# A change to a kernel

A Trainium2 kernel in raw Bass. Each change is traced through the code before it is run; then its result is given, and at the end why.

## The inputs

From the reference program:

~~~python
D_MODEL = 1024
BATCH = 1
SEQ = 2048
DEPTH = 1
MIX_WIDTH = D_MODEL
RET_WIDTH = MIX_WIDTH // 2
CONV_WIDTH = MIX_WIDTH - RET_WIDTH
RET_HEADS = 4
RET_HEAD_DIM = RET_WIDTH // RET_HEADS
CHUNK = 128
CONV_KERNEL = 31
MEM_LEN = 256
XATTN_HEADS = 4
XATTN_HEAD_DIM = D_MODEL // XATTN_HEADS
D_FF = 4 * D_MODEL
ROPE_THETA = 10000.0
EPS = 1e-6
IN_COLS = 4 * RET_WIDTH + 2 * CONV_WIDTH
kernel_name = "hybrid_retention_conformer_xattn_block"
_drawn_inputs = setup_inputs
def setup_inputs(seed: int = 0) -> dict:
    key = jax.random.key(seed)
    ks = jax.random.split(key, 24)
    f32 = jnp.float32
    def nrm(k, shape, scale):
        return jax.random.normal(k, shape, f32) * scale
    def gain(k, shape):
        return 1.0 + 0.05 * jax.random.normal(k, shape, f32)
    g0 = 1.0 - 2.0 ** (-5.0 - np.arange(RET_HEADS, dtype=np.float32))
    base_logit = jnp.asarray(np.log(g0) - np.log1p(-g0), f32)
    return {
        "x": jax.random.normal(ks[0], (BATCH, SEQ, D_MODEL), f32),
        "mem": jax.random.normal(ks[1], (BATCH, MEM_LEN, D_MODEL), f32),
        "positions": jnp.broadcast_to(jnp.arange(SEQ, dtype=jnp.int32), (BATCH, SEQ)),
        "mix_norm_w": gain(ks[2], (DEPTH, D_MODEL)),
        "w_in": nrm(ks[3], (DEPTH, D_MODEL, IN_COLS), D_MODEL ** -0.5),
        "ret_decay_f": base_logit[None] + 0.1 * jax.random.normal(ks[4], (DEPTH, RET_HEADS), f32),
        "ret_decay_b": base_logit[None] + 0.1 * jax.random.normal(ks[5], (DEPTH, RET_HEADS), f32),
        "ret_gn_w": gain(ks[6], (DEPTH, RET_WIDTH)),
        "ret_gn_b": nrm(ks[7], (DEPTH, RET_WIDTH), 0.02),
        "conv_w": nrm(ks[8], (DEPTH, CONV_KERNEL, 1, CONV_WIDTH), CONV_KERNEL ** -0.5),
        "conv_b": nrm(ks[9], (DEPTH, CONV_WIDTH), 0.02),
        "conv_ln_w": gain(ks[10], (DEPTH, CONV_WIDTH)),
        "conv_ln_b": nrm(ks[11], (DEPTH, CONV_WIDTH), 0.02),
        "w_out": nrm(ks[12], (DEPTH, MIX_WIDTH, D_MODEL), MIX_WIDTH ** -0.5),
        "xattn_norm_w": gain(ks[13], (DEPTH, D_MODEL)),
        "mem_norm_w": gain(ks[14], (DEPTH, D_MODEL)),
        "w_xq": nrm(ks[15], (DEPTH, D_MODEL, D_MODEL), D_MODEL ** -0.5),
        "w_xkv": nrm(ks[16], (DEPTH, D_MODEL, 2 * D_MODEL), D_MODEL ** -0.5),
        "w_xo": nrm(ks[17], (DEPTH, D_MODEL, D_MODEL), D_MODEL ** -0.5),
        "mlp_norm_w": gain(ks[18], (DEPTH, D_MODEL)),
        "w_ff1": nrm(ks[19], (DEPTH, D_MODEL, D_FF), D_MODEL ** -0.5),
        "w_ff2": nrm(ks[20], (DEPTH, D_FF, D_MODEL), D_FF ** -0.5),
        "final_norm_w": gain(ks[21], (D_MODEL,)),
    }
def setup_inputs(seed=0):
    import zlib
    import numpy as np
    out = dict(_drawn_inputs(seed))
    spreads = {}
    factors = {'ret_gn_w': 2.829,
     'ret_gn_b': 7.245,
     'conv_b': 3.812,
     'conv_ln_b': 6.903,
     'xattn_norm_w': 8.0,
     'mem_norm_w': 8.0,
     'mlp_norm_w': 6.601}
    for name, (base, spread) in spreads.items():
        noise = np.random.default_rng([zlib.crc32(name.encode()), seed]).standard_normal(out[name].shape)
        drawn = base * np.exp(spread * noise) if base else spread * noise
        out[name] = __import__('jax').numpy.asarray(drawn.astype(out[name].dtype))
    for name, factor in factors.items():
        out[name] = (out[name] * factor).astype(out[name].dtype)
    return out
~~~

## The kernel

This version passes the check below. Parts that the changes do not touch are left out, as marked.

~~~python
from contextlib import ExitStack
import numpy as np
import concourse.bass as bass
from concourse import mybir
F32 = mybir.dt.float32
F32R = mybir.dt.float32r
I32 = mybir.dt.int32
ALU = mybir.AluOpType
ACT = mybir.ActivationFunctionType
AX = mybir.AxisListType
P = 128
ROPE_THETA = 10000.0
# ... lines 13 to 15 left out
def build(nc, x, mem, positions, mix_norm_w, w_in, ret_decay_f, ret_decay_b, ret_gn_w, ret_gn_b,
          conv_w, conv_b, conv_ln_w, conv_ln_b, w_out, xattn_norm_w, mem_norm_w,
          w_xq, w_xkv, w_xo, mlp_norm_w, w_ff1, w_ff2, final_norm_w, rope_freq, out):
    S, D = x.shape[1], x.shape[2]
    M = mem.shape[1]
    KT = D // P
    NC = 512
    NS = S // NC
    HALF = S // 2
    NH = HALF // NC
    R = ret_gn_w.shape[1]
    CW = conv_b.shape[1]
    CT = CW // P
# ... lines 29 to 35 left out
    FF = w_ff1.shape[2]
    FG = FF // D
# ... lines 38 to 48 left out
    SLOT = {"b": 0, "V0": 1, "a": 1, "V1": 0, "q": 0, "O0": 1, "k": 1, "O1": 0, "v": 0, "K0": 1, "Q0": 1, "g": 1, "K1": 0, "Q1": 0}
    NTH = {name: [m for m in SLOT if SLOT[m] == s].index(name) for name, s in SLOT.items()}
    FILLS = 7
    SPLIT = {name: i for i, name in enumerate(m for m in SLOT if m[0] != "Q")}
    BP = len(SPLIT)
    PB = GP // 4
    G_HALF0 = HEADS * GP
    G_XO = NH * KT
    G_FF = G_XO + NH * KT
    G_PER_HALF = G_FF + FG * 2 * NH * KT
    J_HALF0 = HEADS * BP
    J_FF = KT
    J_PER_HALF = J_FF + FG * 2 * KT
    H_XO, H_FF = 16, 32
    H_PER_HALF = H_FF + FG * 16
    Q_PER_HALF = 48
    S_FIRST = ((0, 0), (0, 1), (1, 0), (1, 1))
    N_FIRST = ((0, 0), (1, 0), (0, 1), (1, 1))
# ... lines 67 to 73 left out
    with es:
        def sem(name):
            return es.enter_context(nc.semaphore(name))
        def alloc(stack, name, shape, dt):
            return stack.enter_context(nc.sbuf_tensor(name, shape, dt))
        ident = alloc(es, "ident", [P, P], F32)
        mean_mat = alloc(es, "mean_mat", [P, P], F32)
        sel = alloc(es, "sel", [P, P], F32)
        vec = alloc(es, "vec", [P, 60], F32)
        taps = alloc(es, "taps", [P, TAPS * CT], F32)
        cols = alloc(es, "cols", [P, 8], F32)
        eps, freq, half_pi, io_c = cols[:, 0:1], cols[:, 1:2], cols[:, 2:3], cols[:, 3:5]
# ... lines 86 to 91 left out
        rt, rtx, nrt = (alloc(es, n, [P, 8], F32) for n in ("rt", "rtx", "nrt"))
# ... lines 93 to 98 left out
        V_MIX, V_MEM, V_XN, V_MLP, V_FIN, V_CB, V_LNW, V_LNB, V_GNW, V_GNB = 0, 8, 16, 24, 32, 40, 44, 48, 52, 56
        ps = es.enter_context(nc.psum_tensor("ps", [P, 8, NC], F32))
# ... lines 101 to 154 left out
        with ExitStack() as s3:
# ... lines 156 to 159 left out
            bhi, ahi, alo = (b3(n, (P, KT, NH, NC), F32R) for n in ("bhi", "ahi", "alo"))
            with ExitStack() as over:
                zfin = b3("zfin", (P, KT, NH, NC), F32, over)
            blo = b3("blo", (P, KT, NH, NC), F32R)
            res = b3("res", (P, KT, NH, NC))
# ... lines 165 to 167 left out
            rows = b3("rows", (P, 2, D))
            rstd = b3("rstd", (P, NH, NC))
            sq = b3("sq", (P, 2, NC))
            ssq = b3("ssq", (P, NH, NC))
# ... lines 172 to 184 left out
        mm_done = sem("mm_done")
        bank_free = sem("bank_free")
# ... lines 187 to 200 left out
        def released(eng, g):
            eng.wait_ge(bank_free, g + 1 + G0)
# ... lines 203 to 205 left out
        def wait_alone(eng, which, value):
            eng.wait_ge(which, value)
            eng.sem_inc(passed, 1)
# ... lines 209 to 216 left out
        block = es.enter_context(nc.Block())
# ... lines 218 to 231 left out
            sem(n) for n in ("c_me", "c_cen", "c_sq", "c_va", "c_std", "c_rc", "c_dg", "c_bc", "c_mul", "c_out", "c_st"))
        y_in = [sem(f"y_in{k}") for k in range(KT)]
        xs_in = [sem("xs_in0"), sem("xs_in1")]
        xr_mm, xr_cp = sem("xr_mm"), sem("xr_cp")
        ysp_hi, ysp_lo = sem("ysp_hi"), sem("ysp_lo")
        hi_done, lo_done, z_up = sem("hi_done"), sem("lo_done"), sem("z_up")
        sq_done, ss_zero, ss_done = sem("sq_done"), sem("ss_zero"), sem("ss_done")
        n_mm, n_sq, n_rc = sem("n_mm"), sem("n_sq"), sem("n_rc")
        tok_rc = sem("tok_rc")
        qk_in = [sem("qk_in0"), sem("qk_in1")]
# ... lines 242 to 248 stand in the diff
            def load_weights(j, slot, src):
                sp.wait_ge(w_ready, j + 1)
                sp.dma_start(wraw[:, slot, :, :], src.rearrange("(k p) m -> p k m", p=P)).then_inc(w_full[slot], 16)
            def load_x(n):
                for t in range(4):
                    at = n * NC + t * P
                    sp.dma_start(xt[:, n % 2, t, :], x[0, at:at + P, :]).then_inc(x_in[n % 2][t], 16)
            load_x(0)
            def columns(slot, src):
                sp.dma_start(wraw[:, slot, :, :], src.rearrange("(k p) m -> p k m", p=P)).then_inc(w_full[slot], 16)
# ... lines 259 to 262 left out
            def in_cols(c, name):
                return w_in[0, :, bass.ds((c + COL[name]) * P, P)]
            def first_values(c):
                columns(1, w_xkv[0, :, bass.ds((KT + 2 * c) * P, P)])
            def proj_loads(c):
# ... lines 268 to 270 left out
                columns(0, w_xkv[0, :, bass.ds((KT + 2 * c + 1) * P, P)])
# ... lines 272 to 274 left out
                rows_of(1, w_xo[0, bass.ds(2 * c * P, P), :])
# ... lines 276 to 278 left out
                rows_of(0, w_xo[0, bass.ds((2 * c + 1) * P, P), :])
# ... lines 280 to 282 left out
                columns(1, w_xkv[0, :, bass.ds(2 * c * P, P)])
                split_of(c, "K0")
                columns(1, w_xq[0, :, bass.ds(2 * c * P, P)])
                split_of(c, "v")
                columns(0, w_xkv[0, :, bass.ds((2 * c + 1) * P, P)])
                sp.wait_ge(mm_done, GP * c + GI["T0"] + 2)
                columns(1, in_cols(c, "g"))
                split_of(c, "K1")
                columns(0, w_xq[0, :, bass.ds((2 * c + 1) * P, P)])
# ... lines 292 to 305 left out
            with sp.Fori(1, HEADS) as c:
                sp.wait_ge(mm_done, GP * (c - 1) + GI["T1"] + 2)
# ... lines 308 to 336 left out
            sp.wait_ge(mm_done, GP * (HEADS - 1) + GI["K1"] + 1)
# ... lines 338 to 340 left out
            sp.wait_ge(mm_done, G_HALF0)
# ... lines 342 to 389 left out
            for h in range(2):
                J = J_HALF0 + J_PER_HALF * h
# ... lines 392 to 403 left out
                G = G_HALF0 + G_PER_HALF * h
# ... lines 405 to 440 left out
        def _(pool):
# ... lines 442 to 453 left out
            def split_weights(j, full, slot, used, which=mm_done):
                pool.wait_ge(w_full[slot], full)
                if used is not None:
                    wait_alone(pool, which, used)
                pool.tensor_scalar(whi[:, slot, :, :], wraw[:, slot, :, :], 1.0, 0.0, ALU.mult, ALU.add).then_inc(w_hi, 1)
                pool.wait_ge(w_hi, j + 1)
                pool.tensor_tensor(wlo[:, slot, :, :], wraw[:, slot, :, :], whi[:, slot, :, :],
                                   ALU.subtract).then_inc(w_ready, 1)
# ... lines 462 to 496 left out
            def decayed_q(h):
# ... lines 498 to 500 left out
                for dst, xi in ((q_f, xi_f), (q_b, xi_b)):
                    pool.tensor_tensor(dst[:, :].rearrange("p (c q) -> p c q", q=P),
                                       q_rot_b[:, :].rearrange("p (c q) -> p c q", q=P),
                                       xi[:, bass.ds(h, 1), :].to_broadcast([P, CH, P]), ALU.mult).then_inc(p_qf, 1)
            def gated(h):
                for j, i in enumerate(TURNS[h]):
# ... lines 507 to 509 left out
                    dst = y_stage[:, HEADS - 1, i, :] if h == HEADS - 1 and i < NH else y_b[:, i, :]
                    pool.tensor_tensor(dst, y_b[:, i, :], gb[:, i * NC:(i + 1) * NC], ALU.mult).then_inc(y_out, 1)
            pool.tensor_tensor(cen_mat[:, :], ident[:, :], mean_mat[:, :], ALU.subtract).then_inc(iot, 1)
            pool.wait_ge(l_tab, 32)
            swapped_k(0)
            pool.wait_ge(mm_done, G_HALF0)
            pool.wait_ge(bank_free, G_HALF0 + G0)
# ... lines 517 to 532 left out
            for h in range(HEADS):
# ... lines 534 to 538 left out
                    decayed_q(h + 1)
                if h + 2 < HEADS:
                    straight_k(h + 2)
                    swapped_k(h + 2)
                elif h + 2 == HEADS:
                    for s in range(2):
                        split_weights(J_HALF0 + s, 16 * FILLS * HEADS + 16, s, G_HALF0)
            gated(HEADS - 1)
            leave_phase(pool)
            for h in range(2):
# ... lines 549 to 555 stand in the diff
                    with pool.Fori(0, KT // 2) as i:
                        for s in range(2):
                            split_weights(J + J_FF + 16 * g + 2 * i + s, L + 16 * 4 + 128 * g + 16 * i, s,
                                          G + G_FF + 32 * g + 4 * i + 2 * s - 2)
                    with pool.Fori(0, KT // 2) as i:
                        for s in range(2):
                            split_weights(J + J_FF + 16 * g + KT + 2 * i + s, L + 16 * 4 + 128 * g + 64 + 16 * i, s,
                                          G + G_FF + 32 * g + 16 + 4 * i + 2 * s - 2)
        @block.tensor
        def _(pe):
            def gemm(bank, slot, hi, lo, n, before=None, order=range(KT), block=None, whi=whi, wlo=wlo):
                o = ps[:, bank, 0:n]
                if block is not None:
                    pe.wait_ge(w_hi, block + 1)
                for k in order:
                    if before is not None:
                        before(k)
                    nc.tensor.matmul(o, whi[:, slot, k, :], hi(k), start=(k == order[0]), stop=False)
                    nc.tensor.matmul(o, whi[:, slot, k, :], lo(k), start=False, stop=False)
                if block is not None:
                    pe.wait_ge(w_ready, block + 3)
                for k in order:
                    last = nc.tensor.matmul(o, wlo[:, slot, k, :], hi(k), start=False, stop=(k == order[-1]))
                last.then_inc(mm_done, 1)
            def bank_ready(g):
                pe.wait_ge(bank_free, g + 1)
            pe.wait_ge(consts, 10)
            pe.wait_ge(vec_in, 16 * 11)
            pe.transpose(ps[:, 4, 0:60], vrow[0:60, :], ident[0:60, 0:60]).then_inc(vec_mm, 1)
            pe.transpose(ps[:, 5, 0:TAPS * CT], trow[0:TAPS * CT, :],
                         ident[0:TAPS * CT, 0:TAPS * CT]).then_inc(vec_mm, 1)
            pe.wait_ge(vec_ok, 2)
            def turn_x(n, at, scaled):
                pe.wait_ge(x_sc, scaled)
                for k in range(KT):
                    if at + k >= 4:
                        pe.wait_ge(xt_free, at + k - 3)
                    for t in range(4):
                        tr = pe.transpose(ps[:, 4 + k % 4, t * P:(t + 1) * P], xt[:, n % 2, t, k * P:(k + 1) * P], ident[:, :])
                    tr.then_inc(xt_mm, 1)
            def turn_mem():
                pe.wait_ge(x_sc, 10)
                for k in range(KT):
                    pe.wait_ge(xt_free, 2 * KT + k - 3)
                    for t in range(2):
                        tr = pe.transpose(ps[:, 4 + k % 4, t * P:(t + 1) * P], memt[:, t, k * P:(k + 1) * P], ident[:, :])
# ... lines 602 to 604 left out
            def projections(c):
# ... lines 606 to 608 left out
                def columns(name, n):
                    g = GI[f"{name}{n}"]
                    bank_taken(g)
                    gemm(g % 4, SLOT[name], lambda k: xhi[:, k, n, :], lambda k: xlo[:, k, n, :], NC,
                         block=BP * c + SPLIT[name] if n == 0 else None)
# ... lines 614 to 617 left out
                def values_out(r):
                    slot, first, last = SLOT[f"O{r}"], r == 0, r == 1
# ... lines 620 to 635 left out
                def query_rows(r):
                    slot, g = SLOT[f"Q{r}"], GI[f"T{r}"]
                    pe.wait_ge(w_full[slot], 16 * FILLS * c + 16 * NTH[f"Q{r}"] + 16)
                    for half in range(2):
# ... lines 640 to 642 left out
                        tr.then_inc(mm_done, 1)
                def keys_in(r):
                    slot, first, last = SLOT[f"Q{r}"], r == 0, r == 1
# ... lines 646 to 688 left out
            def value_tokens(h):
                pe.wait_ge(l_v, 16 * h + 16)
                pe.wait_ge(iot, 1)
                for j in range(4):
# ... lines 693 to 698 left out
                    for c in range(4):
                        cc = 4 * j + c
                        last = pe.matmul(ps[:, token_bank(h, j, 0), c * P:(c + 1) * P], vb[:, cc * P:(cc + 1) * P], cen_mat[:, :],
                                         start=True, stop=True)
                    last.then_inc(vt_mm, 1)
            def key_tokens(h):
                pe.wait_ge(k_rot, h + 1)
                for j in range(4):
                    if h and j >= 2:
                        pe.wait_ge(kt_ev, 4 * h + j - 1)
                    for c in range(4):
                        cc = 4 * j + c
                        last = pe.transpose(ps[:, token_bank(h, j, 4), c * P:(c + 1) * P], k_rot_b[:, cc * P:(cc + 1) * P], ident[:, :])
                    last.then_inc(kt_mm, 1)
            def chunk_states(h):
                pe.wait_ge(v2, 2 * h + 1)
                pe.wait_ge(kt_ev, 4 * h + 4)
                for i in range(4):
# ... lines 717 to 720 left out
                    for c in range(4):
                        cc = 4 * i + c
                        last = pe.matmul(ps[:, i, c * P:(c + 1) * P], k_tok[:, cc, :], v_f[:, cc, :], start=True, stop=True)
                    last.then_inc(kvf_mm, 1)
                pe.wait_ge(v2, 2 * h + 2)
                for j, i in enumerate(DOWN):
                    if h:
                        pe.wait_ge(y_aff, 4 * (h - 1) + j + 1)
                    for c in range(4):
                        cc = 4 * i + c
                        last = pe.matmul(ps[:, 4 + i, c * P:(c + 1) * P], k_tok[:, cc, :], v_b[:, cc, :], start=True, stop=True)
                    last.then_inc(kvb_mm, 1)
            def scores_in(h):
                pe.wait_ge(q_rot, h + 1)
                pe.wait_ge(f_scan, 15 * h + 15)
                for i in DOWN:
                    for c in range(4):
                        cc = 4 * i + c
                        last = pe.matmul(ps[:, i, c * P:(c + 1) * P], k_rot_b[:, cc * P:(cc + 1) * P],
                                         q_rot_b[:, cc * P:(cc + 1) * P], start=True, stop=True)
                    last.then_inc(s_mm, 1)
            def retained(h, j):
# ... lines 743 to 746 left out
                for c in range(4):
# ... lines 748 to 751 left out
                    last = pe.matmul(o, q_b[:, cc * P:(cc + 1) * P], st_b[:, cc, :], start=False, stop=True)
                last.then_inc(y_mm, 1)
            def conv_means(h):
                pe.wait_ge(c_in[h % 2], 16 * (h // 2) + 16)
                for c in range(CT):
                    last = pe.matmul(ps[:, 3, :], mean_mat[:, :], cvs[h % 2][:, c, :], start=(c == 0), stop=(c == CT - 1))
                last.then_inc(c_me, 1)
            def conv_vars(h):
                for c in range(CT):
                    pe.wait_ge(c_sq, CT * h + c + 1)
                    for t in range(4):
                        last = pe.matmul(ps[:, 2, t:t + 1], cv_w[:, c % 2, t * P:(t + 1) * P], mean_mat[:, 0:1],
# ... lines 764 to 769 left out
            def turn_back(h):
                for j, i in enumerate(TURNS[h]):
                    pe.wait_ge(y_nrm, 4 * h + j + 1)
                    for c in range(4):
                        last = pe.transpose(ps[:, 4 + i, c * P:(c + 1) * P], yn[:, 4 * i + c, :], ident[:, :])
# ... lines 775 to 822 left out
            def stats(h, count, first):
                pe.wait_ge(ss_done, 2 + count)
                if first is not None:
                    first()
                for n in range(NH):
                    pe.matmul(ps[:, 4 + n, :], mean_mat[:, :], ssq[:, n, :], start=True, stop=True).then_inc(n_mm, 1)
            for h in range(2):
                G = G_HALF0 + G_PER_HALF * h
                J = J_HALF0 + J_PER_HALF * h
# ... lines 832 to 862 left out
                def scores(U):
# ... lines 864 to 873 left out
                    for t in range(2):
                        o = ps[:, 4 + U % 2, t * M:(t + 1) * M]
                        tt = 2 * (u % 2) + t
                        for k in range(KT):
# ... lines 878 to 882 left out
                            last = pe.matmul(o, b, high[:, k * M:(k + 1) * M], start=False, stop=(k == KT - 1))
                    last.then_inc(sc_mm, 1)
                def turn_probs(U):
                    pe.wait_ge(p_nrm, 2 * (16 * h + U) + 2)
                    pe.wait_ge(pt_lo, 16 * h + U + 1)
                    for m in range(2):
                        for t in range(2):
                            last = pe.transpose(ps[:, 6 + U % 2, (2 * m + t) * P:(2 * m + t + 1) * P],
                                                pr[:, U % 2, t, m * P:(m + 1) * P], ident[:, :])
                    last.then_inc(pt_mm, 1)
                def token_sums():
                    pe.wait_ge(ss_done, 2 + Q_PER_HALF * h + 16)
                    pe.wait_ge(xr_cp, 16 * h + 16)
                    for n in range(NH):
                        for t in range(4):
                            last = pe.matmul(ps[:, 7, 4 * n + t:4 * n + t + 1], ssq[:, n, t * P:(t + 1) * P],
                                             mean_mat[:, 0:1], start=True, stop=True)
                    last.then_inc(n_mm, 2)
# ... lines 901 to 905 left out
                def out_product(i, idx):
                    s, n = (N_FIRST if i == 0 else S_FIRST)[idx]
                    g = G + G_XO + 4 * i + idx
                    bank_ready(g)
                    pe.wait_ge(vo_in[i % 2][s], 64 * h + 32 * (i // 2) + 32)
                    high, low = REGION[i % 2]
                    gemm(idx, s, lambda k: ahi[:, k, n, :], lambda k: alo[:, k, n, :], NC,
# ... lines 913 to 916 left out
                for idx in range(1, 4):
                    out_product(0, idx)
                for i in range(1, KT // 2):
                    for idx in range(4):
                        out_product(i, idx)
                def up(i, g, behind=None):
                    product(i, G + G_FF + 32 * g, J + J_FF + 16 * g, bhi, blo,
                            lambda k: pe.wait_ge(lo_done, H + H_XO + (2 * k + 2 if k else 3)), behind=behind)
                def down(i, g):
                    product(i, G + G_FF + 32 * g + 16, J + J_FF + 16 * g + KT, ahi, alo,
                            lambda k: pe.wait_ge(lo_done, H + H_FF + 16 * g + 2 * k + 2))
# ... lines 928 to 963 stand in the diff
            at = 0
            for v in (mix_norm_w, mem_norm_w, xattn_norm_w, mlp_norm_w, final_norm_w.rearrange("(a n) -> a n", a=1),
                      conv_b, conv_ln_w, conv_ln_b, ret_gn_w, ret_gn_b):
                n = v.shape[1] // P
                act.dma_start(vrow[at:at + n, :], v.rearrange("a (k p) -> (a k) p", p=P)).then_inc(vec_in, 16)
                at += n
            act.dma_start(trow[0:TAPS * CT, :], conv_w.rearrange("a t b (c p) -> (a t b c) p", p=P)).then_inc(vec_in, 16)
            act.wait_ge(consts, 10)
            act.activation(junk[:, 0:1], eps[:, :], ACT.Copy).then_inc(p_exp, 4)
            def square(src, to, done):
                if done >= 2:
                    act.wait_ge(x_sq, done - 1)
                act.activation(sqj[:, done % 2, :], src, ACT.Square, accum_out=ssx[:, to:to + 1]).then_inc(x_sq, 1)
# ... lines 977 to 979 left out
            def root(first, last, count):
                act.wait_ge(x_sq, count)
                act.activation(rx[:, first:last], ssx[:, first:last], ACT.Sqrt, bias=eps[:, :], scale=1.0 / D).then_inc(x_rt, 1)
            def high_x(n, at, ahead=None):
                for k in range(KT):
                    act.wait_ge(xt_mm, at + k + 1)
                    act.activation(xhi[:, k, n, :], ps[:, 4 + k % 4, :], ACT.Copy, scale=vec[:, V_MIX + k:V_MIX + k + 1]).then_inc(hi0, 1)
# ... lines 987 to 1000 left out
            for k in range(KT):
                act.wait_ge(xt_mm, 2 * KT + k + 1)
                act.activation(mhi[:, k, :], ps[:, 4 + k % 4, 0:M], ACT.Copy, scale=vec[:, V_MEM + k:V_MEM + k + 1]).then_inc(hi0, 1)
# ... lines 1004 to 1007 left out
            act.activation(lg[:, 1], lg[:, 0], ACT.Exp, scale=-1.0).then_inc(dec_act, 1)
# ... lines 1009 to 1011 left out
            with act.Fori(0, HEADS) as c:
                def evacuated(name, n):
                    g = GI[f"{name}{n}"]
                    act.wait_ge(mm_done, GP * c + g + 1)
                    return ps[:, g % 4, :], proj_free[g % 4]
                def store(name, tile, *chunks):
                    for n in chunks:
# ... lines 1019 to 1023 left out
                        act.activation(st[:, n, :], src, ACT.Silu if name == "g" else ACT.Copy).then_inc(left, 1)
# ... lines 1025 to 1030 left out
                def high(name, dst):
                    g = GI[name]
                    act.wait_ge(mm_done, GP * c + g + 1)
                    act.activation(dst, ps[:, g % 4, 0:M], ACT.Copy).then_inc(kv_hi, 1)
                def query_high(r):
                    slot, g = SLOT[f"Q{r}"], GI[f"T{r}"]
                    for half in range(2):
                        act.wait_ge(mm_done, GP * c + g + half + 1)
                        act.activation(whi[:, slot, 4 * half:4 * half + 4, :].rearrange("p k m -> p (k m)"),
                                       ps[:, (g + half) % 4, :], ACT.Copy).then_inc(wt_hi, 1)
                def made_high(m):
                    act.wait_ge(pre_st[m % 2], 1 + 64 * c + 16 * (m // 2))
                    act.activation(pst[:, m % 2, 0, :], ps[:, 4 + m % 4, :], ACT.Copy).then_inc(pre_hi, 1)
# ... lines 1044 to 1057 left out
                act.dma_start(pos_i[:, :], positions[0:1, bass.ds(c * NC, NC)].to_broadcast([P, NC])).then_inc(tab_in, 16)
# ... lines 1059 to 1066 left out
                act.activation(turns[:, :], turns[:, :], ACT.Sin, bias=half_pi[:, :], scale=-1.0).then_inc(tab_sin, 1)
# ... lines 1068 to 1126 left out
            def affine(h, j):
# ... lines 1128 to 1131 left out
                act.activation(y_b[:, i, :], ps[:, 4 + i, :], ACT.Identity, bias=vec[:, V_GNB + h:V_GNB + h + 1],
                               scale=vec[:, V_GNW + h:V_GNW + h + 1]).then_inc(y_aff, 1)
# ... lines 1134 to 1146 left out
            def split_high(h, tiles):
                for k in tiles:
# ... lines 1149 to 1158 left out
                    act.activation(ahi[:, k, :, :], y_stage[:, k, :, :], ACT.Copy).then_inc(ysp_hi, 1)
# ... lines 1160 to 1206 left out
            for h in range(2):
                G = G_HALF0 + G_PER_HALF * h
                H = H_PER_HALF * h
                Q = Q_PER_HALF * h
                def residual(i, u, hb, qb, norm, order=S_FIRST, half=None):
                    for idx, (s, n) in enumerate(order):
                        e = 4 * i + idx
                        if half is not None:
                            wait_alone(act, xr_mm, 16 * half + e + 1)
                            act.activation(res[:, 2 * i + s, n, :], ps[:, 4 + idx, :], ACT.Copy).then_inc(xr_cp, 1)
                        released(act, u + e)
                        act.activation(bhi[:, 2 * i + s, n, :], res[:, 2 * i + s, n, :], ACT.Copy,
                                       scale=vec[:, bass.ds(norm + 2 * i + s, 1)]).then_inc(hi_done, 1)
                        wait_alone(act, ss_done, qb + e + 1)
                        act.activation(sq[:, idx % 2, :], res[:, 2 * i + s, n, :], ACT.Square).then_inc(sq_done, 1)
                def norm_sqrt(count):
                    for n in range(NH):
                        act.wait_ge(n_mm, 6 * h + count + n + 1)
                        act.activation(rstd[:, n, :], ps[:, 4 + n, :], ACT.Sqrt, bias=eps[:, :], scale=P / D).then_inc(n_sq, 1)
                with act.Fori(h, KT // 2) as i:
                    residual(i, G, H, Q, V_XN, half=h)
                act.wait_ge(n_mm, 6 * h + 2)
                act.activation(rt[:, :], ps[:, 7, 0:8], ACT.Sqrt, bias=eps[:, :], scale=P / D).then_inc(n_sq, 2)
                def exponents(U):
                    act.wait_ge(nb_done, 16 * h + U + 1)
                    for t in range(2):
                        c = 2 * (U % 4) + t
                        act.activation(pr[:, U % 2, t, :], ps[:, 4 + U % 2, t * M:(t + 1) * M], ACT.Exp, bias=nb[:, c:c + 1],
                                       scale=rtx[:, c:c + 1], accum_out=sm[:, c:c + 1]).then_inc(p_exp, 1)
                def probs_high(U):
                    hh, n = U // 4, U % 4 // 2
                    act.wait_ge(pt_mm, 16 * h + U + 1)
                    act.activation(ahi[:, 2 * hh:2 * hh + 2, n, (U % 2) * M:(U % 2 + 1) * M],
                                   ps[:, 6 + U % 2, :].rearrange("p (m k) -> p m k", m=2), ACT.Copy).then_inc(pt_hi, 1)
# ... lines 1241 to 1245 left out
                residual(0, G + G_XO, H + H_XO, Q + 16, V_MLP, N_FIRST)
                with act.Fori(1, KT // 2) as i:
                    residual(i, G + G_XO, H + H_XO, Q + 16, V_MLP)
                norm_sqrt(2)
                def hidden_high(g):
                    with act.Fori(0, KT // 2) as i:
                        for s in range(2):
                            for n in range(NH):
                                e = 4 * i + 2 * s + n
                                act.wait_ge(z_up, 64 * h + 16 * g + e + 1)
                                act.activation(ahi[:, 2 * i + s, n, :], z[:, n, :], ACT.Copy).then_inc(hi_done, 1)
                with act.Fori(0, FG - 1) as g:
                    hidden_high(g)
                hidden_high(FG - 1)
                if h == 0:
# ... lines 1261 to 1290 stand in the diff
        def _(dve):
            start_at_one(dve, conv_step, pre_lo)
            def step(ins, n):
                ins.then_inc(dec_dve, 1)
                dve.wait_ge(dec_dve, n)
            dve.wait_ge(vec_mm, 1)
            dve.tensor_copy(vec[:, :], ps[:, 4, 0:60]).then_inc(vec_ok, 1)
            dve.wait_ge(vec_mm, 2)
            dve.tensor_copy(taps[:, :], ps[:, 5, 0:TAPS * CT]).then_inc(vec_ok, 1)
            def scale_x(n, which):
                dve.wait_ge(x_rt, which)
                dve.reciprocal(rx[:, 4 * n:4 * n + 4], rx[:, 4 * n:4 * n + 4]).then_inc(x_rc, 1)
# ... lines 1303 to 1305 left out
            def low_x(n, at):
                for k in range(KT):
                    dve.wait_ge(hi0, at + k + 1)
                    dve.scalar_tensor_tensor(out=xlo[:, k, n, :], in0=ps[:, 4 + k % 4, :], scalar=vec[:, V_MIX + k:V_MIX + k + 1],
# ... lines 1310 to 1314 left out
            dve.reciprocal(rx[:, 16:18], rx[:, 16:18]).then_inc(x_rc, 1)
# ... lines 1316 to 1319 left out
            for k in range(KT):
                dve.wait_ge(hi0, 2 * KT + k + 1)
                dve.scalar_tensor_tensor(out=mlo[:, k, :], in0=ps[:, 4 + k % 4, 0:M], scalar=vec[:, V_MEM + k:V_MEM + k + 1],
# ... lines 1323 to 1332 left out
            step(dve.tensor_scalar(lg[:, 2], lg[:, 1], 1.0, None, ALU.add), 2)
            step(dve.tensor_scalar(lg[:, 4], lg[:, 2], -1.0, None, ALU.add), 3)
# ... lines 1335 to 1342 left out
            with dve.Fori(0, HEADS) as c:
                def gated(n):
                    g = GI[f"a{n}"]
                    bank_left(dve, c, f"b{n}")
                    dve.wait_ge(mm_done, GP * c + g + 1)
# ... lines 1348 to 1510 left out
            for h in range(HEADS):
                last = h + 1 == HEADS
# ... lines 1513 to 1536 left out
            dve.memset(junk[:, 4:5], 0.0).then_inc(ss_done, 2)
            dve.memset(junk[:, 5:6], 0.0).then_inc(pt_lo, 2)
            for h in range(2):
                G = G_HALF0 + G_PER_HALF * h
                H = H_PER_HALF * h
                Q = Q_PER_HALF * h
                def residual(i, g, hb, qb, norm, order=S_FIRST, half=None):
                    for idx, (s, n) in enumerate(order):
                        e = 4 * i + idx
                        m = 2 * i + s
                        dve.wait_ge(mm_done, g + e + 1)
                        if half is not None:
                            wait_alone(dve, xr_cp, 16 * half + e + 1)
                        dve.tensor_tensor(res[:, m, n, :], ps[:, idx, :], res[:, m, n, :], ALU.add).then_inc(bank_free, 1)
# ... lines 1551 to 1553 left out
                        dve.wait_ge(sq_done, qb + e + 1)
                        dve.wait_ge(ss_done, qb + e + 1 + (order is N_FIRST and idx % 2))
                        dve.tensor_tensor(ssq[:, n, :], ssq[:, n, :], sq[:, idx % 2, :], ALU.add).then_inc(ss_done, 1)
                def norm_recip(count):
                    for n in range(NH):
                        dve.wait_ge(n_sq, 6 * h + count + n + 1)
                        dve.reciprocal(rstd[:, n, :], rstd[:, n, :]).then_inc(n_rc, 1)
                    dve.wait_ge(n_rc, 6 * h + count + 2)
                def zero_sums(count, h=h):
                    dve.memset(ssq[:, :, :], 0.0).then_inc(ss_zero, 1)
# ... lines 1564 to 1570 left out
                dve.wait_ge(n_sq, 6 * h + 2)
                dve.reciprocal(rt[:, :], rt[:, :]).then_inc(n_rc, 2)
                dve.wait_ge(n_rc, 6 * h + 2)
                dve.tensor_scalar(rtx[:, :], rt[:, :], XSCALE, None, ALU.mult).then_inc(tok_rc, 1)
                dve.tensor_scalar(nrt[:, :], rt[:, :], -XSCALE, None, ALU.mult).then_inc(tok_rc, 1)
# ... lines 1576 to 1583 left out
                def normalise(U):
                    u = U % 4
                    dve.wait_ge(p_exp, 2 * (16 * h + U) + 6)
                    dve.reciprocal(ri[:, 2 * u:2 * u + 2], sm[:, 2 * u:2 * u + 2]).then_inc(ri_done, 1)
# ... lines 1588 to 1591 left out
                def probs_low(U):
# ... lines 1593 to 1595 left out
                    dve.tensor_tensor(alo[:, 2 * hh:2 * hh + 2, n, cols], ps[:, 6 + U % 2, :].rearrange("p (m k) -> p m k", m=2),
                                      ahi[:, 2 * hh:2 * hh + 2, n, cols], ALU.subtract).then_inc(pt_lo, 1)
# ... lines 1598 to 1604 left out
                residual(0, G + G_XO, H + H_XO, Q + 16, V_MLP, N_FIRST)
                with dve.Fori(1, KT // 2) as i:
                    residual(i, G + G_XO, H + H_XO, Q + 16, V_MLP)
                norm_recip(2)
                zero_sums(2)
                def hidden(g):
                    with dve.Fori(0, KT // 2) as i:
                        for s in range(2):
                            for n in range(NH):
                                e = 4 * i + 2 * s + n
                                gg = G + G_FF + 32 * g + e
                                dve.wait_ge(mm_done, gg + 1)
                                dve.tensor_tensor(z[:, n, :], ps[:, 2 * s + n, :], rstd[:, n, :], ALU.mult).then_inc(bank_free, 1)
                                released(dve, gg)
                                dve.scalar_tensor_tensor(out=z[:, n, :], in0=z[:, n, :], scalar=0.0, in1=z[:, n, :],
                                                         op0=ALU.max, op1=ALU.mult).then_inc(z_up, 1)
# ... lines 1621 to 1627 stand in the diff
                                e = 4 * i + 2 * s + n
                                m = 2 * i + s
# ... lines 1630 to 1665 stand in the diff
def kernel(**inputs):
    import concourse.bacc as _bacc
    from concourse.bass_utils import run_bass_kernel_spmd as _run
    nc = _bacc.Bacc("TRN2", target_bir_lowering=False, num_devices=1, dynamic_dma_scratch_size=1024)
    arrays, args = {}, []
    for name in _INS:
        a = np.ascontiguousarray(inputs[name])
        arrays[f"in_{name}"] = a
        args.append(nc.dram_tensor(f"in_{name}", a.shape, mybir.dt.from_np(a.dtype), kind="ExternalInput").ap())
    half = 64
# ... lines 1676 to 1682 left out
~~~

## The check

Each version is built for the chip and then run in the instruction-level simulator with its race detector on. The run must end, and the outputs must be finite and agree with the reference within bounds. A version can fail by a data race, a semaphore race, a deadlock, NaN or inf, wrong values, a read of memory that it has not written, or a refusal by the build. The simulator fills memory that was never written with NaN and refuses most reads of bytes that still belong to an earlier tile.

## Change 1, to the kernel above

~~~diff
--- before.py
+++ after.py
@@ -242,7 +242,7 @@
         vo_in = [[sem(f"vo_in{a}{s}") for s in range(2)] for a in range(2)]
         sc_mm, mx_done, nb_done, p_exp, ri_done, p_nrm = (sem(n) for n in ("sc_mm", "mx_done", "nb_done", "p_exp", "ri_done", "p_nrm"))
         pt_mm, pt_hi, pt_lo = (sem(n) for n in ("pt_mm", "pt_hi", "pt_lo"))
-        zf, f_tr, f_cp = sem("zf"), sem("f_tr"), sem("f_cp")
+        zf, f_tr, f_cp, f_cd = sem("zf"), sem("f_tr"), sem("f_cp"), sem("f_cd")
         f_st = [sem("f_st0"), sem("f_st1")]
         @block.sync
         def _(sp):
@@ -549,7 +549,10 @@
                 J = J_HALF0 + J_PER_HALF * h
                 G = G_HALF0 + G_PER_HALF * h
                 L = 16 * FILLS * HEADS + 16 * (J_PER_HALF // 2) * h + 16
-                with pool.Fori(1 - h, KT // 2) as i:
+                if h == 1:
+                    for s in range(2):
+                        split_weights(J + s, L, s, G - 1 + s)
+                with pool.Fori(1, KT // 2) as i:
                     for s in range(2):
                         split_weights(J + 2 * i + s, L + 16 * i, s, G + 4 * i + 2 * s - 2)
                 with pool.Fori(0, FG) as g:
@@ -928,36 +931,66 @@
                 def mlp_sums(s, n):
                     if s == n == 0:
                         stats(h, Q_PER_HALF * h + 32, lambda: pe.wait_ge(p_exp, 32 * h + 32 + 4))
+                def final_sums(n, bank):
+                    pe.wait_ge(ss_done, 2 + Q_PER_HALF * h + 46 + 2 * n)
+                    for t in range(4):
+                        last = pe.matmul(ps[:, bank, 4 * n + t:4 * n + t + 1], ssq[:, n, t * P:(t + 1) * P],
+                                         mean_mat[:, 0:1], start=True, stop=True)
+                    last.then_inc(n_mm, 1)
+                def final_tiles(n, *tiles):
+                    pe.wait_ge(zf, 16 * h + 14 + 2 * n)
+                    for t in tiles:
+                        f = 8 * h + 4 * n + t
+                        if f >= 2:
+                            pe.wait_ge(f_cp, f - 1)
+                            pe.wait_ge(f_cd, f - 1)
+                        for k in range(KT):
+                            if h == 0 and f == 1 and k == 4:
+                                pe.wait_ge(n_sq, 6)
+                            last = pe.transpose(ps[:, 4 + 2 * (t % 2) + k // 4, (k % 4) * P:(k % 4 + 1) * P],
+                                                zfin[:, k, n, t * P:(t + 1) * P], ident[:, :])
+                            if k % 4 == 3:
+                                last.then_inc(f_tr, 1)
+                def last_down():
+                    i, g, j = KT // 2 - 1, G + G_FF + 32 * (FG - 1) + 16, J + J_FF + 16 * (FG - 1) + KT
+                    for idx, (s, n) in enumerate(N_FIRST):
+                        bank_ready(g + 4 * i + idx)
+                        gemm(idx, s, lambda k: ahi[:, k, n, :], lambda k: alo[:, k, n, :], NC, block=j + 2 * i + s if n == 0 else None)
+                        if h == 1 and idx == 2:
+                            bank_ready(G + G_PER_HALF)
+                            final_sums(0, 0)
+                            final_tiles(0, 0, 1)
                 up(0, 0, mlp_sums)
                 with pe.Fori(1, KT // 2) as i:
                     up(i, 0)
                 with pe.Fori(0, KT // 2) as i:
                     down(i, 0)
-                with pe.Fori(1, FG) as g:
+                with pe.Fori(1, FG - 1) as g:
                     with pe.Fori(0, KT // 2) as i:
                         up(i, g)
                     with pe.Fori(0, KT // 2) as i:
                         down(i, g)
-                stats(h, Q_PER_HALF * h + 48, lambda: pe.wait_ge(n_sq, 6 * h + 4))
+                with pe.Fori(0, KT // 2) as i:
+                    up(i, FG - 1)
+                with pe.Fori(0, KT // 2 - 1) as i:
+                    down(i, FG - 1)
+                last_down()
                 if h == 0:
                     mix(0, 1, lambda k: pe.wait_ge(ysp_lo, KT + Y_ORDER.index(k) + 1), "none")
-                pe.wait_ge(n_sq, 6 * h + 6)
-                for n in range(NH):
-                    pe.wait_ge(zf, 16 * h + (16 if h == 0 else 8 * n + 8))
-                    for t in range(4):
-                        f = 8 * h + 4 * n + t
-                        if f >= 2:
-                            pe.wait_ge(f_cp, 2 * f - 2)
-                        for k in range(KT):
-                            last = pe.transpose(ps[:, 4 + 2 * (t % 2) + k // 4, (k % 4) * P:(k % 4 + 1) * P],
-                                                zfin[:, k, n, t * P:(t + 1) * P], ident[:, :])
-                            if k % 4 == 3:
-                                last.then_inc(f_tr, 1)
-                if h == 0:
-                    pe.wait_ge(f_cp, 16)
+                    for n in range(NH):
+                        final_sums(n, 7)
+                    for n in range(NH):
+                        final_tiles(n, 0, 1, 2, 3)
+                    pe.wait_ge(f_cp, 8)
+                    pe.wait_ge(f_cd, 8)
                     for s in range(2):
                         for n in range(NH):
                             turn_residual(0, s, n, 1)
+                else:
+                    final_tiles(0, 2, 3)
+                    bank_ready(G + G_PER_HALF + 1)
+                    final_sums(1, 1)
+                    final_tiles(1, 0, 1, 2, 3)
         @block.scalar
         def _(act):
             start_at_one(act, tab_st, acc_st, o_mm, m_mm, *pre_st, *st_st)
@@ -1261,30 +1294,50 @@
                     act.wait_ge(mm_done, G + G_FF + 32 * (FG - 1) + 16)
                     for k in Y_ORDER:
                         act.dma_start(y_stage[:, k, :, :].rearrange("p a b -> p (a b)"), y_d[k, :, HALF:S]).then_inc(y_in[k], 16)
-                with act.Fori(0, KT // 2) as i:
+                else:
+                    act.wait_ge(mm_done, G + G_FF + 32 * (FG - 1) + 16)
+                def finished(e, m, n):
+                    released(act, G + G_FF + 32 * (FG - 1) + 16 + e)
+                    wait_alone(act, ss_done, Q + 32 + e + 1)
+                    act.activation(sq[:, e % 2 if isinstance(e, int) else n, :], res[:, m, n, :], ACT.Square).then_inc(sq_done, 1)
+                    act.activation(zfin[:, m, n, :], res[:, m, n, :], ACT.Copy, scale=vec[:, bass.ds(V_FIN + m, 1)]).then_inc(zf, 1)
+                def final_root(n, bank):
+                    act.wait_ge(n_mm, 6 * h + 4 + n + 1)
+                    act.activation(rt[:, 4 * n:4 * n + 4], ps[:, bank, 4 * n:4 * n + 4], ACT.Sqrt, bias=eps[:, :], scale=P / D).then_inc(n_sq, 1)
+                def final_rows(n, *tiles):
+                    act.wait_ge(n_rc, 6 * h + 4 + n + 1)
+                    for t in tiles:
+                        f = 8 * h + 4 * n + t
+                        if f >= 2:
+                            act.wait_ge(f_st[f % 2], 16 * (f // 2))
+                        act.wait_ge(f_tr, 2 * f + 1)
+                        act.activation(rows[:, t % 2, 0:NC], ps[:, 4 + 2 * (t % 2), :], ACT.Copy,
+                                       scale=rt[:, 4 * n + t:4 * n + t + 1]).then_inc(f_cp, 1)
+                        act.wait_ge(f_cp, f + 1)
+                        wait_alone(act, f_cd, f + 1)
+                        at = h * HALF + n * NC + t * P
+                        act.dma_start(out[0, at:at + P, :], rows[:, t % 2, :]).then_inc(f_st[t % 2], 16)
+                with act.Fori(0, KT // 2 - 1) as i:
                     for s in range(2):
                         for n in range(NH):
-                            e = 4 * i + 2 * s + n
-                            released(act, G + G_FF + 32 * (FG - 1) + 16 + e)
-                            wait_alone(act, ss_done, Q + 32 + e + 1)
-                            act.activation(sq[:, n, :], res[:, 2 * i + s, n, :], ACT.Square).then_inc(sq_done, 1)
+                            finished(4 * i + 2 * s + n, 2 * i + s, n)
+                for idx, (s, n) in enumerate(N_FIRST):
+                    finished(12 + idx, 6 + s, n)
+                    if h == 1 and idx == 2:
+                        final_root(0, 0)
+                        final_rows(0, 0, 1)
                 if h == 0:
                     act.wait_ge(mm_done, G + G_PER_HALF)
                     split_high(1, Y_ORDER)
-                norm_sqrt(4)
-                for n in range(NH):
-                    for t in range(4):
-                        f = 8 * h + 4 * n + t
-                        if f >= 2:
-                            act.wait_ge(f_st[f % 2], 16 * (f // 2))
-                        for b in range(2):
-                            act.wait_ge(f_tr, 2 * f + b + 1)
-                            act.activation(rows[:, t % 2, b * NC:(b + 1) * NC], ps[:, 4 + 2 * (t % 2) + b, :], ACT.Copy).then_inc(f_cp, 1)
-                        act.wait_ge(f_cp, 2 * f + 2)
-                        at = h * HALF + n * NC + t * P
-                        act.dma_start(out[0, at:at + P, :], rows[:, t % 2, :]).then_inc(f_st[t % 2], 16)
-                if h == 0:
+                    final_root(0, 7)
+                    final_root(1, 7)
+                    final_rows(0, 0, 1, 2, 3)
+                    final_rows(1, 0, 1, 2, 3)
                     residual(0, G_HALF0 + G_PER_HALF, H_PER_HALF, Q_PER_HALF, V_XN, half=1)
+                else:
+                    final_root(1, 1)
+                    final_rows(0, 2, 3)
+                    final_rows(1, 0, 1, 2, 3)
             for s in range(2):
                 act.wait_ge(f_st[s], 128)
         @block.vector
@@ -1621,7 +1674,7 @@
                                 dve.wait_ge(hi_done, H + H_FF + 16 * g + e + 1)
                                 dve.tensor_tensor(alo[:, 2 * i + s, n, :], z[:, n, :], ahi[:, 2 * i + s, n, :],
                                                   ALU.subtract).then_inc(lo_done, 1)
-                def add_hidden(g, squares):
+                def add_hidden(g):
                     with dve.Fori(0, KT // 2) as i:
                         for s in range(2):
                             for n in range(NH):
@@ -1630,36 +1683,51 @@
                                 gg = G + G_FF + 32 * g + 16 + e
                                 dve.wait_ge(mm_done, gg + 1)
                                 dve.tensor_tensor(res[:, m, n, :], ps[:, 2 * s + n, :], res[:, m, n, :], ALU.add).then_inc(bank_free, 1)
-                                if squares:
-                                    dve.wait_ge(sq_done, Q + 32 + e + 1)
-                                    dve.wait_ge(ss_done, Q + 32 + e + 1)
-                                    dve.tensor_tensor(ssq[:, n, :], ssq[:, n, :], sq[:, n, :], ALU.add).then_inc(ss_done, 1)
+                def last_hidden(e, m, n, bank, again):
+                    gg = G + G_FF + 32 * (FG - 1) + 16 + e
+                    dve.wait_ge(mm_done, gg + 1)
+                    dve.tensor_tensor(res[:, m, n, :], ps[:, bank, :], res[:, m, n, :], ALU.add).then_inc(bank_free, 1)
+                    dve.wait_ge(sq_done, Q + 32 + e + 1)
+                    dve.wait_ge(ss_done, Q + 32 + e + 1 + again)
+                    dve.tensor_tensor(ssq[:, n, :], ssq[:, n, :], sq[:, e % 2 if isinstance(e, int) else n, :], ALU.add).then_inc(ss_done, 1)
+                def final_recip(n):
+                    dve.wait_ge(n_sq, 6 * h + 4 + n + 1)
+                    dve.reciprocal(rt[:, 4 * n:4 * n + 4], rt[:, 4 * n:4 * n + 4]).then_inc(n_rc, 1)
+                    dve.wait_ge(n_rc, 6 * h + 4 + n + 1)
+                def final_rows(n, *tiles):
+                    for t in tiles:
+                        f = 8 * h + 4 * n + t
+                        if f >= 2:
+                            wait_alone(dve, f_st[f % 2], 16 * (f // 2))
+                        dve.wait_ge(f_tr, 2 * f + 2)
+                        dve.tensor_scalar(rows[:, t % 2, NC:D], ps[:, 4 + 2 * (t % 2) + 1, :], rt[:, 4 * n + t:4 * n + t + 1], None,
+                                          ALU.mult).then_inc(f_cd, 1)
                 with dve.Fori(0, FG - 1) as g:
                     hidden(g)
-                    add_hidden(g, False)
+                    add_hidden(g)
                 hidden(FG - 1)
-                add_hidden(FG - 1, True)
+                with dve.Fori(0, KT // 2 - 1) as i:
+                    for s in range(2):
+                        for n in range(NH):
+                            last_hidden(4 * i + 2 * s + n, 2 * i + s, n, 2 * s + n, 0)
+                for idx, (s, n) in enumerate(N_FIRST):
+                    last_hidden(12 + idx, 6 + s, n, idx, idx % 2)
+                    if h == 1 and idx == 2:
+                        final_recip(0)
+                        final_rows(0, 0, 1)
                 if h == 0:
                     split_low(1, Y_ORDER)
-                def final_norm(k, n):
-                    dve.scalar_tensor_tensor(out=zfin[:, k, n, :], in0=res[:, k, n, :], scalar=vec[:, V_FIN + k:V_FIN + k + 1],
-                                             in1=rstd[:, n, :], op0=ALU.mult, op1=ALU.mult).then_inc(zf, 1)
-                if h == 0:
-                    norm_recip(4)
-                    for k in range(KT):
-                        for n in range(NH):
-                            final_norm(k, n)
-                else:
-                    for n in range(NH):
-                        dve.wait_ge(n_sq, 6 * h + 4 + n + 1)
-                        dve.reciprocal(rstd[:, n, :], rstd[:, n, :]).then_inc(n_rc, 1)
-                        dve.wait_ge(n_rc, 6 * h + 4 + n + 1)
-                        for k in range(KT):
-                            final_norm(k, n)
-                if h == 0:
+                    final_recip(0)
+                    final_recip(1)
+                    final_rows(0, 0, 1, 2, 3)
+                    final_rows(1, 0, 1, 2, 3)
                     first_sums(1)
                     dve.wait_ge(f_tr, 16)
                     residual(0, G_HALF0 + G_PER_HALF, H_PER_HALF, Q_PER_HALF, V_XN, half=1)
+                else:
+                    final_recip(1)
+                    final_rows(0, 2, 3)
+                    final_rows(1, 0, 1, 2, 3)
 _INS = ['x', 'mem', 'positions', 'mix_norm_w', 'w_in', 'ret_decay_f', 'ret_decay_b', 'ret_gn_w', 'ret_gn_b',
         'conv_w', 'conv_b', 'conv_ln_w', 'conv_ln_b', 'w_out', 'xattn_norm_w', 'mem_norm_w',
         'w_xq', 'w_xkv', 'w_xo', 'mlp_norm_w', 'w_ff1', 'w_ff2', 'final_norm_w']
~~~

### Trace

1. The diff, in order.
 - New semaphore `f_cd`.
 - Pool: in half 1 the first two weight splits are unrolled and wait for `G - 1 + s`; the Fori starts at 1 in both halves.
 - PE: adds `final_sums` (`ssq` into one bank, `n_mm`), `final_tiles` (`zfin` into banks 4 to 7, `f_tr`) and `last_down` (N_FIRST order). The closing `stats` call goes.
 - ACT: `finished` writes `sq` and `zfin`; `final_root` writes `rt`; `final_rows` writes columns 0:NC of `rows` and stores.
 - DVE: `last_hidden`, `final_recip`, and `final_rows` on columns NC:D. `final_norm` goes.

2. Pool splits. `last_down` issues (s,n) = (0,0), (1,0), (0,1), (1,1), and the last `mm_done` total of half 0 is the half-1 `G`. Slot 0 is last used at idx 2, total `G - 1`; slot 1 at idx 3, total `G`. The waits `G - 1 + s` give exactly these. Inside `last_down`, block `j + 6 + s` is split once mm_done shows 4*3 + 2s - 2 = 10 or 12 of the down products, so i=2 has left the slot. No cycle here.

3. Banks of `last_down`. `bank_ready(g)` waits for `g + 1` and `released(g)` for `g + 1 + G0`; the banks turn over by four, so the wait frees the product four earlier. The i=2 products went S_FIRST through banks 0,1,2,3, the last group uses bank idx, and `last_hidden` reads bank `idx`. The dropped `before` waits on `lo_done` were made during the i=0 down products, over all k. The operands are complete.

4. Sums, half 0 (Q=0), base 2. Before element e, `ss_done` is 34+e. `ssq[:, n]` was last written at e-2 in S_FIRST, and 32+e+1 covers that. In the last group e=13 follows e=12 on n=0 and needs 47, which is 32+13+1+1 with `again` = 1; e=14 follows e=11 and needs 46 at most, given 47; e=15 needs 49 and has it. ACT writes `sq[:, e % 2]` after 32+e+1, when e-2 has been consumed. `final_sums(0)` waits for 48, after e=13; `final_sums(1)` for 50, after e=15. Each holds the whole sum.

5. `zfin`. It is allocated in `over`, which closes before `blo` is allocated, so the two plausibly share bytes. Could ACT overwrite `blo` while an up product reads it? `finished(0)` waits for release of the first down product of group FG-1, after every up product in PE order. DVE writes `blo` for half 1 only after `f_tr` 16. The tile waits are 14 and 16 in half 0, 30 and 32 in half 1, matching fourteen and sixteen increments. Closed.

6. Half 1, idx 2, as a deadlock question. PE needs bank 0 released (idx 0) and `ss_done` through e=13. ACT has run 12, 13, 14 and waits for `n_mm` 11; DVE has run idx 2 and waits for `n_sq` 11. PE sums, ACT roots, DVE inverts. PE transposes f=8 and 9, raising `f_tr` to 20, before gemm idx 3, and both readers use those before element 15. Next PE turns f=10 and 11, waiting for 9 and 10 on `f_cp` and `f_cd`, already due. It then sums n=1 in bank 1; ACT's `final_root(1, 1)` precedes its rows 2, 3, and PE does not need them until f=12. No cycle.

7. `rows`. ACT writes one half, DVE the other; ACT waits for both counts f+1 before the store. Reuse at f=2 waits for `f_st[0]` 16, at f=8 for 64, at f=15 for `f_st[1]` 112, on both engines. PE reuses a pair of banks after f-1 on both counters. ACT reads bank 4 or 6 and DVE bank 5 or 7, so those two readers never share a bank. The `rt` slices are read after `n_rc`; half 1 rewrites `rt` after ACT has seen `f_cd` 8.

8. Banks 4 and 5 lost the wait on `n_sq` 6h+4. The MLP roots read them, but DVE's `rstd`, then `z` and `lo_done`, carry that read to PE before any down product. Closed. After the half-0 tiles PE waits for 8 on both counters before `turn_residual`; that covers all four banks.

9. Half 0, the sums in bank 7. PE runs `final_sums(0, 7)`: four one-column matmuls into columns 0 to 3, the last with `n_mm` +1, giving 5. It next runs `final_sums(1, 7)`, whose only wait is `ss_done` 50. ACT, finished with `split_high`, waits for `n_mm` 5 in `final_root(0, 7)` and reads `ps[:, 7, 0:4]`. Does anything hold PE's next four matmuls, into columns 4 to 7 of the same bank, until that read ends? The wait on `n_sq` 6 stands in `final_tiles` at f=1, k=4, after both sums. `ss_done` 50 comes from DVE's element 15, before `split_low`; PE's mix needed `ysp_lo`, so by then it is met. Nothing orders ACT's read of bank 7 against PE's write of bank 7.

10. Do disjoint columns help? The Trainium skill's PSUM page says a TensorE write and a ScalarE read in one bank and quadrant collide even on disjoint columns, and that waits must guard by bank. All 128 partitions are involved on both sides. `token_sums`, also in bank 7, gives its `n_mm` +2 only after all eight columns; the removed `stats` call used banks 4 and 5, one per n. Half 1 uses banks 0 and 1, so only half 0 is exposed. The values would be right if the accesses did not meet: `start=True` clears bits, not columns 0 to 3.

11. Weighing. Counts, slots, aliasing and values close; `P / D` on a 1/P mean gives the same root, with the gain moved into `zfin` and the root applied per token. The one open place is bank 7 in half 0: `n_mm` reaches 5 with PE's next matmuls immediately behind it, so the overlap is close to certain. The forecast is a PSUM bank conflict there; the remaining doubt is whether the detector judges by bank or by byte.

Verdict before the run: it fails with a data race (chance of passing: 36 in 100).

### Result

The version failed with a data race.

~~~text
PsumBankConflict: PSUM bank conflict (core 0): Activation READ(ps) and the earlier PE WRITE(ps) both use PSUM bank 7, partitions 0-31, and nothing orders them: the earlier instruction is PE instruction #8696 and engine Activation is only synchronized with PE instructions through #8692.
Prior Instruction I-6902 :  PE Matmult out=[dt.float32@ps_set+3591:[[4096, 128], [1, 1]]] in=[dt.float32@mean_mat_set:[[128, 128], [1, 1]], dt.float32@ssq_set+896:[[1024, 128], [1, 128]]] start_tensor_calc=True stop_tensor_calc=True tile_size=(128, 128) tile_position=(0, 0)  update:S[n_mm]++1
Current Instruction I-11235 : ACT Activation wait:S[n_mm]>=5 out=[dt.float32@rt_set:[[8, 128], [1, 4]]] in=[dt.float32@ps_set+3584:[[4096, 128], [1, 4]], dt.float32@cols_set:[[8, 128], [1, 1]], 0.125, 0] func=ActivationFunctionType.Sqrt  update:S[n_sq]++1
~~~

## Trying a fix

Step 9 found this: PE I-6902 is the `final_sums(1, 7)` matmul into column 7 of bank 7, carrying `n_mm` to 6. ACT I-11235 is `final_root(0, 7)`, which waits only for 5. A wait for 6 before the first root covers both sums.

~~~diff
--- before.py
+++ after.py
@@ -1330,4 +1330,5 @@
                     act.wait_ge(mm_done, G + G_PER_HALF)
                     split_high(1, Y_ORDER)
+                    act.wait_ge(n_mm, 6)
                     final_root(0, 7)
                     final_root(1, 7)
~~~

With `n_mm` at 6, all eight one-column matmuls are complete before either root reads bank 7, and the next PE write there waits for `n_sq` 6. The sixth increment needs only `ss_done` 50, which DVE raises before `split_low`, so no cycle arises. Half 1 uses banks 0 and 1, each released first. The main risk is a later fault that this one hid, in the tile turns or in the `rows` hand-over. Chance of passing: 84 in 100.

The patched version passed the check.

The pass confirms the missing order between the bank 7 sums and the first root; the patched version was not run on a chip. The patch cures the fault by ordering both half-0 roots after all eight matmuls. It gives up only the overlap of the n=0 root with the n=1 sums, which the rule forbids while both use bank 7. A PE wait for `n_sq` 5 before `final_sums(1, 7)` would be another place for the order; that version was not run.

## Why change 1 failed

The deciding rule, in the message and in the Trainium skill's PSUM page, is that two engines may not use one bank and quadrant unordered, even on disjoint columns. Before the change the closing `stats` call wrote one bank per n, 4 and 5, so the root of n=0 read a bank that the sums of n=1 did not touch. By that page a chip would be harmed when the accesses overlap: `PSUM_COLLISION`, and the reader mostly gets wrong data. That is not run here.

The trace in hindsight. The forecast was right. Step 9 decided it, with the correct count of `n_mm` 5 and the observation that the `n_sq` 6 wait stands after both sums; step 10 supplied the bank rule. One aside in step 11 is false, without effect on the forecast: the gain is not moved into `zfin`, since the removed `final_norm` already multiplied by `vec[:, V_FIN + k:V_FIN + k + 1]` there; only the root moves, from `zfin` to the rows. Steps 3 and 8 lean on the left-out body of `product` for the `lo_done` waits, and step 5 calls the sharing of bytes by `zfin` and `blo` only plausible. The message settles step 11's doubt: the checker judges by bank, since column 7 and columns 0 to 3 share no byte. The patched version, which adds only one wait, shows that the check finds no fault in the splits, the `zfin` reuse, the half-1 interleaving or the `rows` handshake.

To carry over. When a change packs several separately signalled matmul groups into one PSUM bank, check that a reader released by an early group's increment is ordered against the later groups' writes to that bank in the same 32-partition quadrants, even on disjoint columns.
